# A change to a kernel

A Trainium2 kernel in Tile. Each change is traced through the code before it is run; then its result is given, and at the end why.

## The inputs

From the reference program:

~~~python
D_MODEL = 1024
BATCH = 1
SEQ = 512
DEPTH = 2
LRU_WIDTH = D_MODEL // 2
LRU_BLOCKS = 8
LRU_BLOCK = LRU_WIDTH // LRU_BLOCKS
CONV_WIDTH = 4
LRU_C = 8.0
RET_HEADS = 8
RET_DIM = 64
RET_WIDTH = RET_HEADS * RET_DIM
RET_CHUNK = 128
RET_THETA = 10000.0
AB_IN = 2 * LRU_WIDTH + 4 * RET_WIDTH
AB_OUT = LRU_WIDTH + RET_WIDTH
NSA_HEADS = 16
NSA_KV_GROUPS = 4
NSA_HEAD_DIM = 64
NSA_REP = NSA_HEADS // NSA_KV_GROUPS
KV_WIDTH = NSA_KV_GROUPS * NSA_HEAD_DIM
CMP_LEN = 32
CMP_STRIDE = 16
SLC_LEN = 64
SLC_TOPK = 16
WINDOW = 512
NSA_QBLOCK = 32
ROPE_THETA = 500000.0
ROT_DIM = NSA_HEAD_DIM // 4
NSA_IN = NSA_HEADS * NSA_HEAD_DIM + 6 * KV_WIDTH + 3 * NSA_HEADS
FFN_HIDDEN = ((8 * D_MODEL // 3 + 255) // 256) * 256
EPS = 1e-6
NEG = -1e30
BIG = 1e30
N_EVEN = (DEPTH + 1) // 2
N_ODD = DEPTH // 2
kernel_name = 'hybrid_rglru_retention_nsa'
~~~

The reference program's inputs, by name, type and shape:

~~~text
x: float32 [1, 512, 1024]
attn_norm: float32 [2, 1024]
ab_w_in: float32 [1, 1024, 3072]
conv_w: float32 [1, 4, 512]
conv_b: float32 [1, 512]
gate_a_w: float32 [1, 8, 64, 64]
gate_a_b: float32 [1, 512]
gate_x_w: float32 [1, 8, 64, 64]
gate_x_b: float32 [1, 512]
lru_lambda: float32 [1, 512]
ab_w_out: float32 [1, 1024, 1024]
nsa_w_in: float32 [1, 1024, 2608]
cmp_pe_k: float32 [1, 32, 64]
cmp_k_w1: float32 [1, 2048, 64]
cmp_k_w2: float32 [1, 64, 64]
cmp_pe_v: float32 [1, 32, 64]
cmp_v_w1: float32 [1, 2048, 64]
cmp_v_w2: float32 [1, 64, 64]
nsa_w_out: float32 [1, 1024, 1024]
ffn_norm: float32 [2, 1024]
ffn_w1: float32 [2, 1024, 2816]
ffn_w3: float32 [2, 1024, 2816]
ffn_w2: float32 [2, 2816, 1024]
final_norm: float32 [1024]
~~~

## The kernel

This version passes the check below. Parts that the changes do not touch are left out, as marked.

~~~python
from contextlib import ExitStack
from functools import partial
import numpy as np
import concourse.bass as bass
import concourse.tile as tile
from concourse import mybir
F32 = mybir.dt.float32
F32R = mybir.dt.float32r
AF = mybir.ActivationFunctionType
ALU = mybir.AluOpType
AX = mybir.AxisListType
PSUM = bass.MemoryType.PSUM
P = 128
D = 1024
S = 512
NT = S // P
KD = D // P
LW = 512
RH = 8
RD = 64
H = 16
G = 4
R = 4
DH = 64
FH = 2816
NH = FH // P
CL = 32
CS = 16
NC = (S - CL) // CS + 1
ROT = 16
EPS = 1e-6
NEG = -1e30
NSET = 6
BUFS_W = 4
class Weights:
    def __init__(self, trunk, part):
        self.trunk, self.part, self.parts = trunk, part, []
    def at(self, a, b):
        n = self.part
        i = a // n
        assert (b - 1) // n == i
        while len(self.parts) <= i:
            self.parts.append(self.trunk.next_part())
        return tuple(x[:, a - n * i:b - n * i] for x in self.parts[i])
class Trunk:
    def __init__(self, ctx, tc, a, out, dbg=None, upto=99):
        self.tc, self.nc, self.a, self.out, self.dbg, self.upto = tc, tc.nc, a, out, dbg or {}, upto
        e = ctx.enter_context
        self.const = e(tc.tile_pool(name="const", bufs=1))
        self.big = e(tc.tile_pool(name="big", bufs=13))
        self.gr = e(tc.tile_pool(name="gr", bufs=12))
        self.sm = e(tc.tile_pool(name="sm", bufs=12))
        self.wr = e(tc.tile_pool(name="wr", bufs=BUFS_W))
        self.wh = e(tc.tile_pool(name="wh", bufs=BUFS_W))
        self.wl = e(tc.tile_pool(name="wl", bufs=BUFS_W))
        self.pa = e(tc.tile_pool(name="pa", bufs=4, space=PSUM))
        self.pb = e(tc.tile_pool(name="pb", bufs=2, space=PSUM))
        self.pc = e(tc.tile_pool(name="pc", bufs=2, space=PSUM))
        self.dram = e(tc.tile_pool(name="dram", bufs=1, space=bass.MemoryType.DRAM))
# ... lines 60 to 62 left out
    def b8(self, shape, dt=F32, name="b8"):
        return self.big.tile(shape, dt, tag="b8", name=name)
    def g2(self, shape, dt=F32, name="g2"):
        return self.gr.tile(shape, dt, tag="g2", name=name)
    def s1(self, shape, name, dt=F32):
        return self.sm.tile(shape, dt, tag="sm", name=name)
    def psA(self, name):
        return self.pa.tile([P, 512], F32, tag="a", name=name)
    def psB(self, name):
        return self.pb.tile([P, 512], F32, tag="b", name=name)
    def psC(self, name):
        return self.pc.tile([P, 512], F32, tag="c", name=name)
    def tap(self, name, ap):
        if name in self.dbg:
            self.nc.sync.dma_start(self.dbg[name], ap)
    def raw(self):
        return self.wr.tile([P, 2048], F32, tag="wr", name="wr")
    def pair(self):
        return tuple(p.tile([P, 1024], F32R, tag=t, name=n) for p, t, n in ((self.wh, "wh", "whi"), (self.wl, "wl", "wlo")))
    def load(self):
        while self.sources and self.n_loaded < self.n_freed + BUFS_W:
            src, n = self.sources.pop(0)
            w = self.raw()[:, 0:n]
            self.nc.sync.dma_start(w, src)
            self.loaded.append(w)
            self.n_loaded += 1
    def freed(self):
        self.n_freed += 1
        self.load()
    def take(self):
        self.load()
        return self.loaded.pop(0)
    def split(self, x):
        n = x.shape[1]
        hi, lo = (t[:, 0:n] for t in self.pair())
        k = 2 if n > 512 else 1
        for i in range(k):
            c = slice(i * n // k, (i + 1) * n // k)
            self.nc.scalar.copy(hi[:, c], x[:, c])
        self.nc.vector.tensor_tensor(lo, x, hi.bitcast(F32), op=ALU.subtract)
        return hi, lo
    def plan(self, name, idx, n, part=1024):
        self.sources.append((self.a[name][idx], n))
        def parts():
            w = self.take()
            for c in range(0, n, part):
                yield self.split(w[:, c:min(c + part, n)])
            self.freed()
        self.streams.append(parts())
    def plan_set(self, name, idx, n):
        b11, b21, b12, b22 = (self.a[name][idx + (j,)] for j in range(4))
        self.sources += [(b, n) for b in (b11, b21, b22)]
        def both(x, more):
            for c in (slice(0, n // 2), slice(n // 2, n)):
                w = self.split(x[:, c])
                if more is not None:
                    self.nc.gpsimd.dma_start(x[:, c], more[:, c], accum_op=ALU.add)
                yield w
# ... lines 121 to 134 left out
        self.streams.append(parts())
    def prefetch(self, n):
        while self.streams and len(self.ready) < n:
            with self.tc.high_priority(offset=10):
                x = next(self.streams[0], None)
            if x is None:
                self.streams.pop(0)
            else:
                self.ready.append(x)
    def next_part(self):
        self.prefetch(1 + self.ahead)
        return self.ready.pop(0)
    def unit(self, part=1024):
        return Weights(self, part)
    def mm3(self, ps, terms, first=True, last=True, onto=False):
        mm = partial(self.nc.tensor.matmul, skip_group_check=onto)
        n = len(terms)
        for k, (ah, al, bh, bl) in enumerate(terms):
            mm(ps, ah, bh, start=(first and k == 0), stop=False)
            mm(ps, ah, bl, start=False, stop=False)
            mm(ps, al, bh, start=False, stop=(last and k == n - 1))
    def stream_t(self, HH, HL, name="ps_t"):
        w = [self.unit(), self.unit()]
        ps = [self.psA(name) for _ in range(4)]
        for i in range(4):
            for t in range(4):
                c = slice(t * P, (t + 1) * P)
                terms = []
                for k in (2 * i, 2 * i + 1):
                    wk = w[k // 4].at(k % 4 * S, (k % 4 + 1) * S)
                    if name == "ps_y":
                        terms.append((wk[0][:, c], wk[1][:, c], HH(k), HL(k)))
                    else:
                        terms.append((HH(k)[:, c], HL(k)[:, c], wk[0], wk[1]))
                self.mm3(ps[t], terms, i == 0, i == 3)
                if i == 3:
                    yield t, ps[t]
                yield 4 * i + t, None
    def new_hg(self):
        hi = [self.b8([P, 4, S], F32R, name="hgh") for _ in range(2)]
        lo = [self.b8([P, 4, S], F32R, name="hgl") for _ in range(2)]
        return hi, lo
    def put_hg(self, hg, k, h, gcol):
        nc = self.nc
        hi, lo = hg[0][k // 4][:, k % 4, :], hg[1][k // 4][:, k % 4, :]
        nc.scalar.activation(hi, h, AF.Copy, scale=gcol)
        nc.vector.scalar_tensor_tensor(lo, h, gcol, hi.bitcast(F32), op0=ALU.mult, op1=ALU.subtract)
    def new_sg(self):
        t = lambda *n: self.b8([P, *n], F32R, name="sg")
        return t(2, 4, 256), [t(4, 2, 256) for _ in range(2)], [[t(2, 4, 256) for _ in range(2)] for _ in range(2)]
    def sg_at(self, sg, n, p, c):
        i = int(n[-1])
        if n == "A11":
            return tuple(sg[0][:, z, p, c] for z in range(2))
        if n[0] == "A":
            return tuple(sg[1][z][:, p, 0 if n == "A12" else 1, c] for z in range(2))
        return tuple(sg[2][z][p // 2][:, p % 2, i - 1, c] for z in range(2))
    def put_sg(self, sg, k, h, gain):
        V, A = self.nc.vector, self.nc.scalar
        x = self.g2([P, 2, 256], name="xg")
        A.activation(x.rearrange("p t s -> p (t s)"), h, AF.Copy, scale=gain[:, k:k + 1])
        p = k // 2
        def put(hi, lo, v):
            A.copy(hi, v)
            V.tensor_tensor(lo, v, hi.bitcast(F32), op=ALU.subtract)
        if k % 2 == 0:
            self.even = x
            put(*(sg[0][:, z, p, :] for z in range(2)), x[:, 0])
            return
        x, y = self.even, x
        put(*(sg[1][z][:, p] for z in range(2)), y)
        u, v = (self.g2([P, 2, 256], name="sx") for _ in range(2))
        V.tensor_tensor(u[:, 0], x[:, 1], y[:, 1], op=ALU.subtract)
        V.tensor_tensor(u[:, 1], u[:, 0], x[:, 0], op=ALU.subtract)
        V.tensor_tensor(v[:, 0], x[:, 0], x[:, 1], op=ALU.subtract)
        V.tensor_tensor(v[:, 1], y[:, 0], u[:, 1], op=ALU.add)
        for i, w in ((0, u), (2, v)):
            put(*(sg[2][z][p // 2][:, p % 2, i:i + 2] for z in range(2)), w)
    def strassen(self, sg, n, after, last):
        nc = self.nc
        V, A = nc.vector, nc.scalar
        w = self.unit(2 * n)
        ps = {}
        rest = {}
        def keep(b, name, i, r):
            c = rest[name, i] = self.g2([P, S], name="part")[:, 0:n]
            A.activation(c, ps[b, i][:, 0:n], AF.Copy, scale=r())
        def add(b, name, i, r):
            c = rest.pop((name, i))
            V.scalar_tensor_tensor(c, ps[b, i][:, 0:n], r(), c, op0=ALU.mult, op1=ALU.add)
            after(name, i, c)
        R = lambda t: (lambda: self.rtok[:, t:t + 1])
        N = lambda t: (lambda: self.ntok[:, t:t + 1])
        for j, (b, op) in enumerate((("X", "A11"), ("Y", "A12"), ("V", "S1"), ("V", "S4"), ("X", "S2"), ("X", "S3"), ("Z", "A22"))):
# ... lines 229 to 233 left out
            for i in range(2):
                if first:
                    ps[b, i] = self.psA("ps_" + b) if b in "XV" else self.psB("ps_" + b)
                o = ps[b, i][:, 0:n]
                self.mm3(o, [self.sg_at(sg, op, p, slice(i * P, (i + 1) * P)) + w.at((j * 4 + p) * n, (j * 4 + p + 1) * n) for p in range(4)], first, True, j in (3, 4, 5))
                if j == 1:
                    add("Y", "11", i, R(i))
# ... lines 241 to 251 left out
    def stat_start(self):
        self.acc = self.const.tile([P, S], F32, tag="acc", name="acc", bufs=1)
    def stat_add(self, k, h, c=slice(0, S), last_apart=False):
        nc = self.nc
        if k == 0:
            nc.scalar.activation(self.acc[:, c], h, AF.Square)
            return
        sq = self.g2([P, S], name="sq")[:, c]
        nc.scalar.activation(sq, h, AF.Square)
        if k < KD - 1 or not last_apart:
            nc.vector.tensor_tensor(self.acc[:, c], self.acc[:, c], sq, op=ALU.add)
        return sq
    def stat_r(self, tiles=range(NT), last=None):
        nc = self.nc
        n = len(tiles)
        ps = self.psC("ps_stat")
        for j, part in enumerate([self.acc] if last is None else [self.acc, last]):
            for i, t in enumerate(tiles):
                nc.tensor.matmul(ps[:, i:i + 1], part[:, t * P:(t + 1) * P] if j == 0 else part[:, i * P:(i + 1) * P], self.ones[:, 0:1], start=(j == i == 0),
                                 stop=(i == n - 1 and (j == 1 or last is None)))
        ms = self.s1([P, NT], "ms")[:, 0:n]
        nc.vector.tensor_scalar(ms, ps[:, 0:n], 1.0 / D, EPS, op0=ALU.mult, op1=ALU.add)
        r = self.const.tile([P, NT], F32, tag="rtok", name="rtok", bufs=2)[:, 0:n]
        nc.gpsimd.tensor_tensor(r, ms, self.mhalf[:, 0:n], op=ALU.pow)
        return r
    def stat_bc(self, r):
        n = r.shape[1]
        pb = self.psC("ps_rbc")
        for t in range(n):
            self.nc.tensor.transpose(pb[:, t * P:(t + 1) * P], r[:, t:t + 1].to_broadcast([P, P]), self.ident)
        return pb[:, 0:n * P]
    def stat_rb(self, r):
        rb = self.const.tile([P, S], F32, tag="rbc", name="rbc", bufs=1)
        self.nc.scalar.copy(rb, self.stat_bc(r))
        return rb
    def setup(self):
        nc, a, c = self.nc, self.a, self.const
        self.vec = c.tile([P, 72], F32, name="vec")
        nc.scalar.dma_start(self.vec, a["vec"])
        self.ones = c.tile([P, 8], F32, name="ones")
# ... lines 292 to 295 left out
        for i in range(10):
            nc.tensor.matmul(pz[:, 0:P], z, z, start=True, stop=True)
        nc.scalar.copy(self.ones[:, 4:8], self.ones[:, 0:4])
        self.mhalf = c.tile([P, 8], F32, name="mhalf")
# ... lines 300 to 304 left out
    def setup2(self):
        nc, a, c = self.nc, self.a, self.const
        self.ident = c.tile([P, P], F32, name="ident")
        nc.sync.dma_start(self.ident, a["ident"])
        self.tab = c.tile([P, a["tab"].shape[1]], F32, name="tab")
# ... lines 310 to 314 left out
        def take(n):
            nonlocal o
            t = self.tab[:, o:o + n]
            o += n
            return t
# ... lines 320 to 333 left out
    def softplus(self, behind):
        nc = self.nc
        V = nc.vector
        t = lambda n: self.const.tile([P, 4], F32, name="sp_" + n)
# ... lines 338 to 346 left out
        V.tensor_tensor(s2, s, s, op=ALU.mult)
        terms = 9
        V.memset(acc, 1.0 / (2 * terms + 1))
        for j in range(terms - 1, -1, -1):
            V.tensor_tensor(acc, acc, s2, op=ALU.mult)
            V.tensor_scalar(acc, acc, 1.0 / (2 * j + 1), None, op0=ALU.add)
# ... lines 353 to 359 left out
    def layer0(self):
        nc, a = self.nc, self.a
        V, A, Q, T = nc.vector, nc.scalar, nc.gpsimd, nc.tensor
        for u in range(2, 12):
            self.plan("w0t", u, 2048)
        for u in range(4):
            self.plan("w0o", u, 2048)
        self.setup()
        hg = self.new_hg()
        HH = lambda k: hg[0][k // 4][:, k % 4, :]
        HL = lambda k: hg[1][k // 4][:, k % 4, :]
# ... lines 371 to 387 left out
        self.setup2()
        px = [self.psA("ps_x") for _ in range(3)] + [self.psB("ps_x")]
        for k in range(KD):
            wh, wl = (w[:, (k % 2) * S:(k % 2 + 1) * S] for w in wx[k // 2])
            for m in range(4):
                c = slice(m * P, (m + 1) * P)
                T.matmul(px[m], wh[:, c], HH(k), start=(k == 0), stop=False)
                T.matmul(px[m], wl[:, c], HH(k), start=False, stop=False)
                T.matmul(px[m], wh[:, c], HL(k), start=False, stop=(k == KD - 1))
            if k == KD - 2:
                r = self.stat_r()
        rb = self.stat_rb(r)
        self.prefetch(2)
        xc = self.b8([P, 4, S], name="xc")
        tt = self.b8([P, 4, S], name="tt")
        iv = self.b8([P, 4, S], name="iv")
        for m in range(4):
# ... lines 405 to 410 left out
            for ax, dst, bias in ((0, tt, self.gab), (1, iv, self.gxb)):
                pg = self.psC("ps_gate")
                T.matmul(pg, self.gw[m // 2][:, m % 2, ax, :], c, start=True, stop=True)
                last = A.activation(dst[:, m, :], pg, AF.Sigmoid, bias=bias[:, m:m + 1])
        sp4, sp8 = self.softplus(last_c)
        rdec = {}
        for nm, dec in (("q", self.qdec), ("k", self.kdec)):
            t = self.const.tile([P, NT, RH], F32, name="rdec_" + nm)
# ... lines 419 to 421 left out
        def project(nm):
            dst = tok[nm] = self.b8([P, NT, S], name="tok_" + nm)
            turns = []
            for t, ps in self.stream_t(HH, HL):
# ... lines 426 to 428 left out
                if nm in "vg":
                    with self.tc.high_priority(offset=60):
                        A.activation(dst[:, t, :], ps, AF.Copy if nm == "v" else AF.Silu, scale=r[:, t:t + 1])
                else:
                    e = self.g2([P, S], name="e_qk")
                    with self.tc.high_priority(offset=60):
# ... lines 435 to 471 left out
        for _ in steps:
# ... lines 473 to 476 left out
        for m, ps in self.stream_t(HH, HL, "ps_y"):
# ... lines 478 to 485 left out
        for _ in project("g"):
# ... lines 487 to 492 left out
        self.stat_start()
        w = [self.unit() for _ in range(4)]
        def part(m, z):
            oh, ol = ret if z else (lruH, lruL)
            o = (m % 2 * 8 + 4 * z) * P
            self.mm3(ps[m], [w[m // 2].at(o + k * P, o + k * P + P) + (oh[:, k, :], ol[:, k, :]) for k in range(4)], z == 0, z == 1)
        ps = {}
        for m in range(8):
            if m == 0:
                for n in range(4):
                    ps[n] = self.psA("ps_f")
                    part(n, 0)
            if m > 3:
                ps[m] = self.psA("ps_f")
                part(m, 0)
            part(m, 1)
# ... lines 509 to 514 left out
    def retention_core(self, tok):
        nc = self.nc
        V, A, Q, T = nc.vector, nc.scalar, nc.gpsimd, nc.tensor
        zs = None
        for t in range(NT):
# ... lines 520 to 529 left out
            for p in range(4):
                for par in range(2):
                    rows = slice(par * RD, (par + 1) * RD)
                    T.matmul(pss[par][:, p * P:(p + 1) * P], tr["k"][rows, p, :], tr["q"][rows, p, :], start=True, stop=True)
            for ps in pss:
                sx = self.g2([P, 4, P], name="sT")
                V.tensor_tensor(sx, ps.rearrange("p (a b) -> p a b", a=4), self.tri.unsqueeze(1).broadcast_to([P, 4, P]), op=ALU.mult)
                sT.append(sx)
            po = self.psB("ps_o")
            first = True
            if zs is not None:
                for p in range(4):
                    T.matmul(po[:, p * P:(p + 1) * P], tr["q"][:, p, :], zs[:, p, :], start=first, stop=False)
                    first = False
            for h in range(RH):
                T.matmul(po[:, h * RD:(h + 1) * RD], sT[h % 2][:, h // 2, :], vt[:, h * RD:(h + 1) * RD], start=first, stop=(h == RH - 1))
                first = False
            if t < NT - 1:
                pz = self.psC("ps_z")
                for p in range(4):
                    T.matmul(pz[:, p * P:(p + 1) * P], kt[:, p * P:(p + 1) * P], vt[:, p * P:(p + 1) * P], start=True, stop=True)
                zp, zs = zs, self.g2([P, 4, P], name="zs")
                V.tensor_tensor(zs, pz.rearrange("p (a b) -> p a b", a=4), self.bd.unsqueeze(1).broadcast_to([P, 4, P]), op=ALU.mult)
# ... lines 553 to 569 left out
    def retention_out(self, o, g):
        nc = self.nc
        V, A, Q, T = nc.vector, nc.scalar, nc.gpsimd, nc.tensor
# ... lines 573 to 584 left out
    def after(self, inst, dep):
        self.tc.add_manual_dep(
            getattr(inst, "ins", inst), getattr(dep, "ins", dep).name,
            mybir.DependencyInfo(mybir.DependencyClass.NoSync, mybir.DependencyReason.DATA), reason="table order")
    def plan_ffn(self, layer):
        for ph in range(3):
            for j in range(2):
                if ph < 2:
                    self.plan_set("wff%d" % layer, (2 * ph + j,), 2048)
                else:
                    self.plan_set("wfg%d" % layer, (j,), 1536)
            for j in range(2):
                if ph < 2:
                    self.plan("w2a%d" % layer, 2 * ph + j, 2048)
                else:
                    self.plan("w2b%d" % layer, j, 1536)
            for j in range(2):
                if ph < 2:
                    self.plan("w2c%d" % layer, 2 * ph + j, 2048)
                else:
                    self.plan("w2d%d" % layer, j, 1536, 768)
    def ffn(self, layer, sg, gain_next, want_hg=True):
        nc = self.nc
        V, A, Q, T = nc.vector, nc.scalar, nc.gpsimd, nc.tensor
# ... lines 609 to 612 left out
        def flush(j):
            while later and later[0][0] <= j:
                later.pop(0)[1]()
        for ph in range(3):
            gs = []
            for q in range(2):
                n = S if ph < 2 else 3 * P
                nj = n // P
                g = [self.b8([P, 4, S], F32R, name="g" + x) for x in "hl"]
                gs.append((g, nj))
                vals = {}
                def turn(t, v, g=g, nj=nj):
                    pt = self.psC("ps_tr")
                    for j in range(nj):
                        T.transpose(pt[:, j * P:(j + 1) * P], v[:, j * P:(j + 1) * P], self.ident)
                    p4 = pt[:, 0:nj * P].rearrange("p (j c) -> p j c", j=nj)
                    hi, lo = (x[:, 0:nj, t * P:(t + 1) * P] for x in g)
                    A.copy(hi, p4)
                    V.tensor_tensor(lo, p4, hi.bitcast(F32), op=ALU.subtract)
                def after(name, i, c):
                    if name[1] == "2":
                        A.activation(c, c, AF.Silu)
                    t = 2 * (name[0] == "2") + i
                    if t not in vals:
                        vals[t] = c
                        return
                    u = vals.pop(t)
                    V.tensor_tensor(c, c, u, op=ALU.mult)
                    later.append((6 if t < 2 else 8, partial(turn, t, c)))
                def before(j):
                    if j == 1 and self.rtok is None:
                        self.rtok = self.stat_r()
                        self.ntok = self.const.tile([P, NT], F32, tag="ntok", name="ntok", bufs=2)
                        V.tensor_scalar(self.ntok, self.rtok, -1.0, None, op0=ALU.mult)
                    flush(j)
# ... lines 648 to 656 left out
            def part(ps, q, first, last, w, c=slice(0, S)):
                (gh, gl), n = gs[q]
                self.mm3(ps, [w(j) + (gh[:, j, c], gl[:, j, c]) for j in range(n)], first, last)
            def done(m, ps):
                hm = h[m // 4][:, m % 4, :]
                V.tensor_tensor(hm, ps, hm, op=ALU.add)
                if ph == 2:
                    if want_hg:
                        self.put_hg(hn, m, hm, gain_next[:, m:m + 1])
                    self.stat_add(m, hm)
                    if not want_hg:
                        A.activation(hm, hm, AF.Copy, scale=self.gain[4][:, m:m + 1])
            flush(7)
            w = [self.unit(), self.unit()]
            ps = [self.psA("ps_2") for _ in range(4)]
            nj = [gs[q][1] for q in range(2)]
            at = lambda w, i: w.at(i * P, i * P + P)
            for m in range(4):
                part(ps[m], 0, True, False, lambda j: at(w[0], m * nj[0] + j))
                if m == 2:
                    flush(99)
            for m in range(4):
                part(ps[m], 1, False, True, lambda j: at(w[1], m * nj[1] + j))
                done(m, ps[m])
            w = self.unit(sum(nj) * P)
            for m in range(4, 8):
                if ph == 2 and not want_hg and m >= 6:
                    tail.append((m, h[m // 4][:, m % 4, :]))
                    continue
                p2 = self.psA("ps_2")
                for q in range(2):
                    part(p2, q, q == 0, q == 1, lambda j: at(w, (m - 4) * sum(nj) + q * nj[0] + j))
                done(m, p2)
        late = iter(())
        for c in (slice(0, S // 2), slice(S // 2, S)) if tail else ():
            for m, hm in tail:
                ps = self.psB("ps_2")[:, c]
                for q in range(2):
                    part(ps, q, q == 0, q == 1, lambda j: at(w, (m - 4) * sum(nj) + q * nj[0] + j), c)
                    if q == 0 or m == 6:
                        next(late, 0)
                V.tensor_tensor(hm[:, c], ps, hm[:, c], op=ALU.add)
                last = self.stat_add(m, hm[:, c], c, True)
                A.activation(hm[:, c], hm[:, c], AF.Copy, scale=self.gain[4][:, m:m + 1])
            for _ in late:
                pass
            late = self.final(c, last)
        for _ in late:
            pass
        return hn
    def rope(self, x, n, cos, sin):
        V, Q = self.nc.vector, self.nc.gpsimd
        hf = ROT // 2
        cs, sn = (t.unsqueeze(1).unsqueeze(1).broadcast_to([P, n, 2, hf]) for t in (cos, sin))
        t = self.g2([P, 2, n, 2, hf], name="rope")
        c, s = t[:, 0], t[:, 1]
        v = x[:, :, 0:ROT].rearrange("p n (z d) -> p n z d", z=2)
        V.tensor_tensor(c, v, cs, op=ALU.mult)
        V.tensor_tensor(s, v, sn, op=ALU.mult)
        V.tensor_tensor(v[:, :, 0], c[:, :, 0], s[:, :, 1], op=ALU.subtract)
        V.tensor_tensor(v[:, :, 1], c[:, :, 1], s[:, :, 0], op=ALU.add)
    def twice(self, dst, src, scale):
        self.nc.scalar.activation(dst, src.unsqueeze(2).broadcast_to(list(dst.shape)), AF.Copy, scale=scale)
    def load_gates(self):
        nc = self.nc
        raw = self.g2([P, KD, 48], name="wg_raw")
        nc.sync.dma_start(raw, self.a["w1g"].rearrange("p (k c) -> p k c", k=KD))
        self.wg = [self.g2([P, 4, 96], F32R, name="wg") for _ in range(2)]
        for i, w in enumerate(self.wg):
            x = raw[:, 4 * i:4 * i + 4]
            nc.scalar.copy(w[:, :, 0:48], x)
            nc.vector.tensor_tensor(w[:, :, 48:96], x, w[:, :, 0:48].bitcast(F32), op=ALU.subtract)
    def layer1(self, hg):
        nc, a, tc = self.nc, self.a, self.tc
        V, A, Q, T = nc.vector, nc.scalar, nc.gpsimd, nc.tensor
        self.identr = self.const.tile([P, P], F32R, name="identr")
        A.copy(self.identr, self.ident)
        self.triNeg = self.const.tile([P, P], F32R, name="triNeg")
        A.copy(self.triNeg, self.tneg)
        hdram = self.dram.tile([KD, P, S], F32, name="hdram")
# ... lines 737 to 740 left out
        c2 = self.const.tile([P, 2, DH + 16], F32, name="cw2")
        nc.gpsimd.dma_start(c2, a["cw2"])
        pes_all = self.const.tile([P, 2, DH], F32, name="pes")
        def pe_weights(x):
            t = self.b8([P, 16, DH], name="pew")
            self.after(V.tensor_tensor(t, cw[:, x], c2[:, x, DH:DH + 16].unsqueeze(2).broadcast_to([P, 16, DH]), op=ALU.mult), mark)
            w = pes_all[:, x]
            self.after(V.tensor_reduce(w, t.rearrange("p m d -> p d m"), axis=AX.X, op=ALU.add), mark)
            return w
        def pe_bias(x):
            pb = self.psC("ps_cb")
            T.matmul(pb[0:DH, 0:1], pes[x], self.ones[:, 0:1], start=True, stop=True)
            cb = self.s1([P, 1], "cb")
            A.copy(cb[0:DH], pb[0:DH, 0:1])
            return cb
        HH = lambda k: hg[0][k // 4][:, k % 4, :]
        HL = lambda k: hg[1][k // 4][:, k % 4, :]
        wg = lambda k: self.wg[k // 4][:, k % 4, :]
        ps = self.psA("ps_g")
        for k in range(KD):
            T.matmul(ps[0:96, :], wg(k), HH(k), start=(k == 0), stop=(k == KD - 1))
            if k < KD - 1:
                T.matmul(ps[0:48, :], wg(k)[:, 0:48], HL(k), start=False, stop=False)
            if k == KD - 2:
                T.matmul(ps[0:48, :], wg(KD - 1)[:, 0:48], HL(KD - 1), start=False, stop=False)
        gf = self.g2([P, S], name="gf")
        A.copy(gf[0:96, :], ps[0:96, :])
        first = self.stream_t(HH, HL)
        for _ in range(4):
# ... lines 770 to 774 left out
        gate = self.const.tile([P, NT, 48], F32, name="gate")
        p4 = pt[:, 0:NT * 96].rearrange("p (t z c) -> p t z c", t=NT, z=2)
        A.copy(gate, p4[:, :, 0])
        V.tensor_tensor(gate, p4[:, :, 1], gate, op=ALU.add)
        for t in range(NT):
            A.activation(gate[:, t, :], gate[:, t, :], AF.Sigmoid, scale=r[:, t:t + 1])
        r8 = self.const.tile([P, NT], F32, name="r8")
        mark = V.tensor_scalar(r8, r, DH ** -0.5, None, op0=ALU.mult)
        pes = [pe_weights(x) for x in range(2)]
        T2 = [self.b8([P, G, S], name="t2") for _ in range(2)]
        KH, KL = ([self.b8([P, 2, 2, S], F32R, name="k" + n) for _ in range(2)] for n in "hl")
        VV = []
        deferred = []
        now = 0
        def flush(lag=3):
            nonlocal now
            now += 1
            while deferred and deferred[0][0] <= now - lag:
                deferred.pop(0)[1]()
        for t, ps in first:
# ... lines 795 to 802 left out
            def turn(t=t, kvs=kvs):
                for x in range(2):
                    pt = self.psC("ps_tr")
                    for g in range(G):
                        T.transpose(pt[:, g * P:(g + 1) * P], kvs[x][:, g * P:(g + 1) * P], self.ident)
                    p4 = pt.rearrange("p (g c) -> p g c", g=G)
                    (A.copy if x else V.tensor_copy)(T2[x][0:DH, :, t * P:(t + 1) * P], p4[0:DH])
                    s0 = 1 if t == 0 else 0
                    A.copy(T2[x][DH:P, :, t * P + s0 - 1:(t + 1) * P - 1], p4[DH:P, :, s0:])
            deferred.append((now, turn))
        def compress():
            cbias = [pe_bias(x) for x in range(2)]
            for x in range(2):
# ... lines 816 to 826 left out
                p2 = self.psC("ps_c2")
                T.matmul(p2[:, 0:DH], hid[0:DH], c2[0:DH, x, 0:DH], start=True, stop=True)
                if x:
                    vc = self.const.tile([P, G, P], F32R, tag="rbc", name="vc", bufs=1)
                    A.activation(vc.rearrange("p g c -> p (g c)"), self.tab[:, 0:G * P], AF.Copy, scale=0.0)
                    for g in range(G):
                        rows = slice(32 * g, 32 * g + 32)
                        A.copy(vc[rows, g, 0:DH], p2[rows, 0:DH])
                        V.tensor_tensor(vc[rows, g, DH:P], p2[rows, 0:DH], vc[rows, g, 0:DH].bitcast(F32), op=ALU.subtract)
                    continue
                kc = self.g2([P, 2, DH], name="kc")
# ... lines 838 to 841 left out
                kc2 = self.const.tile([P, G, 2, 32], F32R, name="kc2")
                p3 = pt[:, 0:P].rearrange("p (g n) -> p g n", g=G)
                A.copy(kc2[:, :, 0], p3)
                V.tensor_tensor(kc2[:, :, 1], p3, kc2[:, :, 0].bitcast(F32), op=ALU.subtract)
            return kc2, vc
        for b in range(2):
            vv = self.b8([P, NT, G, P], F32R, name="vv")
            for t, ps in self.stream_t(HH, HL):
                if ps is None:
                    flush()
                    if b == 0 and t == 9:
                        kc2, vc = compress()
                    continue
                ks = self.g2([P, G, 2, DH], name="ks")
                self.twice(ks, ps[:, 0:G * DH].rearrange("p (g d) -> p g d", g=G), r[:, t:t + 1])
                self.rope(ks.rearrange("p g z d -> p (g z) d"), 2 * G, self.pcos[:, t, :], self.psin[:, t, :])
                kf = ks.rearrange("p g z d -> p (g z d)")
                vp = ps[:, G * DH:].rearrange("p (g d) -> p g d", g=G)
                vh, vl = vv[:, t, :, 0:DH], vv[:, t, :, DH:P]
                A.activation(vh, vp, AF.Copy, scale=r[:, t:t + 1])
                V.scalar_tensor_tensor(vl, vp, r[:, t:t + 1], vh.bitcast(F32), op0=ALU.mult, op1=ALU.subtract)
                def turn(b=b, t=t, kf=kf):
                    pt = self.psC("ps_tr")
                    for g in range(G):
                        T.transpose(pt[:, g * P:(g + 1) * P], kf[:, g * P:(g + 1) * P], self.ident)
                    p4 = pt.rearrange("p (g c) -> p g c", g=G)
                    for gp in range(2):
                        dh, dl = (x[gp][:, b, :, t * P:(t + 1) * P] for x in (KH, KL))
                        A.copy(dh, p4[:, 2 * gp:2 * gp + 2])
                        V.tensor_tensor(dl, p4[:, 2 * gp:2 * gp + 2], dh.bitcast(F32), op=ALU.subtract)
                deferred.append((now, turn))
            VV.append(vv)
        halves = ((2, 3), (1, 0))
        QS = {t: self.b8([P, H, P], F32R, name="qs") for t in halves[0]}
        qlate = self.b8([P, 2, H, DH], name="qlate")
        stacked = set()
        def stack(t, qf, c):
            pt = self.psC("ps_tr")
            for p in range(4):
                T.transpose(pt[:, p * P:(p + 1) * P], qf[:, p * P:(p + 1) * P], self.ident)
            p4 = pt.rearrange("p (g c) -> p g c", g=4)
            for par in range(2):
                hi, lo = (slice(0, DH), slice(DH, P))[::1 - 2 * par]
                hs = QS[t][:, 8 * c + par:8 * c + 8:2, :]
                A.copy(hs[hi], p4[hi])
                V.tensor_tensor(hs[lo], p4[hi], hs[hi].bitcast(F32), op=ALU.subtract)
            stacked.add((t, c))
        def by_tile(w, ts):
            for t in ts:
                ps = self.psA("ps_t")
                cc = slice(t * P, (t + 1) * P)
                for k0 in range(0, KD, 2):
                    self.mm3(ps, [(HH(k)[:, cc], HL(k)[:, cc]) + w[k // 4].at(k % 4 * S, (k % 4 + 1) * S) for k in (k0, k0 + 1)], k0 == 0, k0 == KD - 2)
                    yield t, None
                flush(0)
                yield t, ps
        def queries(c, tiles):
            for t, ps in tiles:
                if ps is None:
                    if c == 0:
                        flush()
                    yield
                    continue
                late = t in halves[1]
                qt = qlate[:, halves[1].index(t), 8 * c:8 * c + 8, :] if late else self.g2([P, 8, DH], name="qt")
                A.activation(qt, ps.rearrange("p (h d) -> p h d", h=8), AF.Copy, scale=r8[:, t:t + 1])
                self.rope(qt, 8, self.pcos[:, t, :], self.psin[:, t, :])
                if not late:
                    deferred.append((now, lambda t=t, qt=qt: stack(t, qt.rearrange("p h d -> p (h d)"), c)))
                yield
            if c:
                flush(0)
        for _ in queries(0, self.stream_t(HH, HL)):
            pass
        fill = queries(1, by_tile([self.unit(), self.unit()], halves[0] + halves[1]))
        OH, OL = ([self.b8([P, 4, S], F32R, name="o" + n) for _ in range(2)] for n in "hl")
        self.attention(QS, stack, stacked, qlate, halves, KH, KL, VV, kc2, vc, gate, OH, OL, fill)
        for u in range(4):
            self.plan("w1o", u, 2048)
        self.plan_ffn(1)
        h = self.h = [self.b8([P, 4, S], name="h") for _ in range(2)]
        for k in range(KD):
            nc.sync.dma_start(h[k // 4][:, k % 4, :], hdram[k])
        hn = self.new_sg()
        self.stat_start()
        for m in range(KD):
            if m % 2 == 0:
                w = self.unit()
            ps = self.psA("ps_p")
            self.mm3(ps, [w.at((m % 2 * 8 + k) * P, (m % 2 * 8 + k + 1) * P) + (OH[k // 4][:, k % 4, :], OL[k // 4][:, k % 4, :]) for k in range(8)])
            hm = h[m // 4][:, m % 4, :]
            V.tensor_tensor(hm, ps, hm, op=ALU.add)
            self.put_sg(hn, m, hm, self.gain[3])
            self.stat_add(m, hm)
        self.tap("h2", h[0])
        return hn
    def attention(self, QS, stack, stacked, qlate, halves, KH, KL, VV, kc2, vc, gate, OH, OL, fill):
        nc = self.nc
        V, A, Q, T = nc.vector, nc.scalar, nc.gpsimd, nc.tensor
        cmp_pt = {}
        out_ps = {}
        def compressed(i):
            while not {(i, 0), (i, 1)} <= stacked:
                yield
            q = QS[i]
            pc = self.g2([P, H, 32], name="pcmp")
            pr = pc.rearrange("p (r g) n -> p r g n", g=G)
            mask = self.cmask[:, i:i + 1, :].unsqueeze(1).broadcast_to([P, R, 2, 32])
            for half in range(2):
                ps = self.psA("ps_s")
                ph = ps.rearrange("p (r g z n) -> p r g z n", r=R, g=2, z=2)
                for h in range(8 * half, 8 * half + 8):
                    g, r = h // R, h % R
                    T.matmul(ph[:, r, g % 2], q[:, h, :], kc2[:, g], start=True, stop=True)
                    if h % 4 == 3:
                        yield
                dst = pr[:, :, 2 * half:2 * half + 2, :]
                V.tensor_tensor(dst, ph[:, :, :, 0, :], mask, op=ALU.add)
                V.tensor_tensor(dst, ph[:, :, :, 1, :], dst, op=ALU.add)
                yield
            mx = self.s1([P, H], "mx")
            V.tensor_reduce(mx, pc, axis=AX.X, op=ALU.max)
            yield
            Q.tensor_tensor(pc, pc, mx.unsqueeze(2).broadcast_to([P, H, 32]), op=ALU.subtract)
            yield
            A.activation(pc, pc, AF.Exp)
            yield
            sc = self.s1([P, H], "sc")
            V.tensor_reduce(sc, pc, axis=AX.X, op=ALU.add)
            V.reciprocal(sc, sc)
            gv = gate[:, i, :].rearrange("p (g r b) -> p b r g", g=G, r=R)
            s3 = sc.rearrange("p (r g) -> p r g", r=R)
            V.tensor_tensor(s3, s3, gv[:, 0], op=ALU.mult)
            if i == 0:
                V.tensor_scalar(sc, sc, self.vis0, None, op0=ALU.mult)
            yield
            Q.tensor_tensor(pc, pc, sc.unsqueeze(2).broadcast_to([P, H, 32]), op=ALU.mult)
            yield
            yield
            pt = self.psC("ps_tr")
            pcf = pc.rearrange("p h n -> p (h n)")
            for r in range(R):
                T.transpose(pt[:, r * P:(r + 1) * P], pcf[:, r * P:(r + 1) * P], self.ident)
            ch, cl = (self.g2([P, S], F32R, name="pc" + n) for n in "hl")
            A.copy(ch, pt)
            V.tensor_tensor(cl, pt, ch.bitcast(F32), op=ALU.subtract)
            cmp_pt[i] = ch, cl
            yield
        def late(t):
            QS[t] = self.b8([P, H, P], F32R, name="qs")
            for c in range(2):
                stack(t, qlate[:, halves[1].index(t), 8 * c:8 * c + 8, :].rearrange("p h d -> p (h d)"), c)
                yield
        class Unit:
            pass
        def make(i, g, bs):
            u = Unit()
            u.i, u.g, u.bs, u.nk, u.n = i, g, bs, (i + 1) * P, len(bs)
            u.heads = [(u, r) for r in range(R)]
            u.blocks = [(u, b, j) for b in range(u.n) for j in range(i + 1)]
            return u
        def head_s(u, r):
            if r == 0:
                u.p = self.probs().rearrange("p (r b x) -> p r b x", r=R, b=u.n)
                u.rs = self.sm.tile([P, R, u.n], F32, tag="rs", name="rs")
                u.kh, u.kl = (x[u.g // 2][:, u.bs[0]:u.bs[-1] + 1, u.g % 2, 0:u.nk] for x in (KH, KL))
            h = R * u.g + r
            ps = self.psA("ps_s")
            u.ps = ps[:, 0:u.n * u.nk].rearrange("p (b x) -> p b x", b=u.n)
            q = QS[u.i][:, h, :]
            T.matmul(u.ps, q, u.kh, start=True, stop=False)
            T.matmul(u.ps, q, u.kl, start=False, stop=False)
            T.matmul(u.ps[:, :, u.i * P:u.nk], self.identr, self.triNeg.unsqueeze(1).broadcast_to([P, u.n, P]), start=False, stop=True)
        def head_m(u, r):
            u.nm = self.sm.tile([P, 2], F32, tag="nm", name="nm")
            V.tensor_reduce(u.nm[:, 0:u.n], u.ps, axis=AX.X, op=ALU.max, negate=True)
        def head_e(u, r):
            for b in range(u.n):
                A.activation(u.p[:, r, b, 0:u.nk], u.ps[:, b, :], AF.Exp, bias=u.nm[:, b:b + 1], accum_out=u.rs[:, r, b:b + 1])
        def norm(u):
            gb = gate[:, u.i, :].rearrange("p (h b) -> p h b", b=3)[:, R * u.g:R * u.g + R, u.bs[0] + 1:u.bs[-1] + 2]
            V.reciprocal(u.rs, u.rs)
            Q.tensor_tensor(u.rs, u.rs, gb, op=ALU.mult)
        def scale(u, r):
            for b in range(u.n):
                x = u.p[:, r, b, 0:u.nk]
                Q.tensor_tensor(x, x, u.rs[:, r, b:b + 1].broadcast_to([P, u.nk]), op=ALU.mult)
        def block_t(u, b, j):
            u.pt = self.psC("ps_tr")
            for r in range(R):
                T.transpose(u.pt[:, r * P:(r + 1) * P], u.p[:, r, b, j * P:(j + 1) * P], self.ident)
            u.th, u.tl = (self.g2([P, S], F32R, name="pt" + n) for n in "hl")
        def block_hi(u, b, j):
            A.copy(u.th, u.pt)
        def block_lo(u, b, j):
            V.tensor_tensor(u.tl, u.pt, u.th.bitcast(F32), op=ALU.subtract)
            u.last = u.th, u.tl
        def block_v(u, b, j, th, tl):
            br = u.bs[b]
            k = (u.i, u.g)
            if br == 0 and j == 0:
                out_ps[k] = self.psB("ps_o")
            T.matmul(out_ps[k], VV[br][:, j, u.g, :], th, start=(br == 0 and j == 0), stop=False)
            T.matmul(out_ps[k], VV[br][:, j, u.g, :], tl, start=False, stop=False)
            if br == 1 and j == u.i:
                while u.i not in cmp_pt:
                    advance()
                ch, cl = cmp_pt[u.i]
                T.matmul(out_ps[k], vc[:, u.g, :], ch, start=False, stop=False)
                T.matmul(out_ps[k], vc[:, u.g, :], cl, start=False, stop=True)
        def finish(i, g):
            po = out_ps.pop((i, g))
            up = self.g2([P, S], name="up")
            A.copy(up[0:DH], po[DH:P])
            yield
            o = self.g2([P, 2, P], name="o")
            p5, u5 = (x.rearrange("p (k z c) -> p k z c", k=2, z=2) for x in (po, up))
            for par in range(2):
                V.tensor_tensor(o[par * DH:(par + 1) * DH], p5[0:DH, :, par, :], u5[0:DH, :, par, :], op=ALU.add)
            yield
            c = slice(2 * (g % 2), 2 * (g % 2) + 2)
            oh, ol = (x[g // 2][:, c, i * P:(i + 1) * P] for x in (OH, OL))
            A.copy(oh, o)
            yield
            Q.tensor_tensor(ol, o, oh.bitcast(F32), op=ALU.subtract)
            yield
        tiles = halves[0] + halves[1]
        units = [make(i, g, bs) for i in tiles for g in range(G) for bs in (((0,), (1,)) if i >= 2 else ((0, 1),))]
        side = [compressed(tiles[0])]
        def advance():
            if side and next(side[0], 0) == 0:
                side.pop(0)
                advance()
        LAG = 3
        prio = self.tc.high_priority
        pend = []
        for n in range(len(units) + LAG):
            us = units[n] if n < len(units) else None
            un = units[n - 1] if 0 <= n - 1 < len(units) else None
            uv = units[n - LAG] if n >= LAG else None
            if us is not None and us.g == us.bs[0] == 0:
                at = tiles.index(us.i)
                if at + 1 < NT:
                    t = tiles[at + 1]
                    side += ([late(t)] if t in halves[1] else []) + [compressed(t)]
            nb = len(uv.blocks) if uv else 0
            for sl in range(max(R, nb)):
                hd = us.heads[sl] if us and sl < R else None
                bl = uv.blocks[sl] if sl < nb else None
                while us and (us.i, us.g // 2) not in stacked:
                    if next(fill, 0) == 0:
                        advance()
                if hd:
                    head_s(*hd)
                if bl:
                    block_t(*bl)
                if hd:
                    with prio(offset=12):
                        head_m(*hd)
                if bl:
                    block_hi(*bl)
                if hd:
                    with prio(offset=-6):
                        head_e(*hd)
                if bl:
                    with prio(offset=-12):
                        block_lo(*bl)
                if un and sl < R:
                    if sl == 0:
                        with prio(offset=-6):
                            norm(un)
                    scale(un, sl)
                if len(pend) >= 2:
                    args = pend.pop(0)
                    block_v(*args)
                    u, b, j = args[:3]
                    if u.bs[b] == 1 and j == u.i:
                        side.insert(0, finish(u.i, u.g))
                if bl:
                    pend.append(bl + uv.last)
                for _ in range(2 if len(side) > 2 else 1):
                    advance()
                next(fill, 0)
        while pend:
            block_v(*pend.pop(0))
        while side:
            advance()
        for i, g in list(out_ps):
            for _ in finish(i, g):
                pass
    def probs(self):
        return self.wr.tile([P, 2048], F32, tag="wr", name="prob")
    def final(self, c, last):
        nc = self.nc
        n = (c.stop - c.start) // P
        t0 = c.start // P
        r = self.stat_r(range(t0, t0 + n), last)
        yield
        pb = self.stat_bc(r)
# ... lines 1141 to 1146 left out
    def run(self):
# ... lines 1148 to 1151 left out
        for u in range(10):
            self.plan("w1t", u, 2048)
        hg = self.ffn(0, hg, self.gain[2])
        self.tap("h1", self.h[0])
# ... lines 1156 to 1158 left out
        if self.upto == 2:
            return
        self.ffn(1, hg, None, want_hg=False)
def tables():
    f = np.float32
# ... lines 1164 to 1169 left out
    ang2 = (pos[:, None] * inv2).astype(f).astype(np.float64)
    tk = lambda t: t.reshape(NT, P, -1).transpose(1, 0, 2).reshape(P, -1)
    i = np.arange(P)
    tri = (i[:, None] <= i[None, :]) * 1.0
    bd = (i[:, None] // 64 == i[None, :] // 64) * 1.0
    cend = (np.arange(32) * CS + CL - 1).astype(f)
    ang3 = np.tile((cend[:, None] * inv2).astype(f).astype(np.float64), (4, 1))
# ... lines 1177 to 1184 left out
def pack(i):
# ... lines 1186 to 1189 left out
    o["xT"] = c(i["x"][0].T.reshape(KD, P, S))
    feat = lambda v: v.reshape(-1, P).T
    o["vec"] = c(np.concatenate(
        [feat(i["attn_norm"][0]), feat(i["ffn_norm"][0]), feat(i["attn_norm"][1]), feat(i["ffn_norm"][1]), feat(i["final_norm"])]
# ... lines 1194 to 1203 left out
    w = i["ab_w_in"][0]
    fm = lambda w, mk: c(w.reshape(w.shape[0] // P, P, -1, mk, P).transpose(2, 1, 3, 0, 4).reshape(w.shape[1] // P // mk, P, -1))
    tm = lambda w: c(w.reshape(2, 4, P, -1, 512).transpose(3, 0, 2, 1, 4).reshape(-1, P, 2048))
    sec = lambda n: w[:, n * 512:(n + 1) * 512]
    o["w0t"] = tm(np.concatenate([sec(n) for n in (1, 4, 2, 3, 0, 5)], axis=1))
    wo = i["ab_w_out"][0]
    o["w0o"] = fm(wo, 2)
    for l in range(2):
        a, b, w2 = i["ffn_w1"][l], i["ffn_w3"][l], i["ffn_w2"][l]
        blocks = lambda c: np.stack([v.reshape(4, 2, P, -1)[:, z, :, c].transpose(1, 0, 2).reshape(P, -1) for v, z in ((b, 0), (b, 1), (a, 0), (a, 1))])
        o["wff%d" % l] = c(np.stack([blocks(slice(512 * q, 512 * q + 512)) for q in range(4)]))
        o["wfg%d" % l] = c(np.stack([blocks(slice(2048 + 384 * q, 2432 + 384 * q)) for q in range(2)]))
        t2 = w2.reshape(NH, P, 8, P)
        w2u = lambda j, m: t2[slice(*j)][:, :, slice(*m)].transpose(1, 2, 0, 3).reshape(P, -1)
        o["w2a%d" % l] = c(np.stack([w2u((4 * q, 4 * q + 4), (0, 4)) for q in range(4)]))
        o["w2b%d" % l] = c(np.stack([w2u((16 + 3 * q, 19 + 3 * q), (0, 4)) for q in range(2)]))
        o["w2c%d" % l] = c(np.stack([w2u((8 * ph, 8 * ph + 8), (4 + 2 * q, 6 + 2 * q)) for ph in range(2) for q in range(2)]))
        o["w2d%d" % l] = c(np.stack([w2u((16, 22), (4 + 2 * q, 6 + 2 * q)) for q in range(2)]))
    w = i["nsa_w_in"][0]
    o["w1t"] = tm(np.concatenate([w[:, 1024:2560].reshape(D, 3, 512).reshape(D, -1), w[:, :1024]], axis=1))
    o["w1g"] = c(w[:, 2560:].reshape(KD, P, 48).transpose(1, 0, 2).reshape(P, -1))
    o["w1o"] = fm(i["nsa_w_out"][0], 2)
    o["cw1"] = c(np.stack([i["cmp_%s_w1" % n][0].reshape(2, 8, P, DH).transpose(2, 1, 0, 3).reshape(P, 16, DH) for n in "kv"], axis=1))
    c2 = np.zeros((P, 2, DH + 16), f)
    for x, n in enumerate("kv"):
# ... lines 1229 to 1232 left out
def kernel(**inputs):
    import concourse.bacc as bacc
    from concourse.bass_utils import run_bass_kernel_spmd
    arrays = pack(inputs)
    nc = bacc.Bacc("TRN2", target_bir_lowering=False, num_devices=1)
    a = {n: nc.dram_tensor(n, v.shape, mybir.dt.from_np(v.dtype), kind="ExternalInput").ap() for n, v in arrays.items()}
    out = nc.dram_tensor("out_0_dram", (KD, P, S), F32, kind="ExternalOutput").ap()
    with tile.TileContext(nc) as tc, ExitStack() as ctx:
        Trunk(ctx, tc, a, out).run()
    r = run_bass_kernel_spmd(nc, [arrays], core_ids=[0])
    o = np.asarray(r.results[0]["out_0_dram"]).reshape(D, S)
    return np.ascontiguousarray(o.T)[None]
~~~

## The check

Each version is built for the chip and then run in the instruction-level simulator with its race detector on. The run must end, and the outputs must be finite and agree with the reference within bounds. A version can fail by a data race, a semaphore race, a deadlock, NaN or inf, wrong values, a read of memory that it has not written, or a refusal by the build. The simulator fills memory that was never written with NaN and refuses most reads of bytes that still belong to an earlier tile. Tile gives a tile its slot at its first write; tiles of one tag take their slots in the order in which the code first writes them, while other ready work may be reordered; a deadlock over slots is found when the kernel is built. The race detector takes semaphore waits and drains, with what follows from them, as order. Queue order serves between TensorE's matmuls and transposes, except in the row-tile case below; on another engine it does not order a compute instruction's write after an earlier compute instruction's read, whatever the distance. It also counts as data races, when nothing orders them, two engines on one PSUM bank and 32-partition quadrant, reads included; two matmuls from different row tiles of one tiling mode into one bank and quadrant; and two Pool instructions in which different Q7 cores both read or both write the same 16 partitions, the cores being counted from each operand's start partition. A wait on an engine's compute instruction covers its earlier compute instructions. Most reads of SBUF or PSUM bytes last written under another tensor's name are refused, padding included.

## Change 1, to the kernel above

~~~diff
--- before.py
+++ after.py
@@ -915,20 +915,29 @@
             pass
         fill = queries(1, by_tile([self.unit(), self.unit()], halves[0] + halves[1]))
         OH, OL = ([self.b8([P, 4, S], F32R, name="o" + n) for _ in range(2)] for n in "hl")
-        self.attention(QS, stack, stacked, qlate, halves, KH, KL, VV, kc2, vc, gate, OH, OL, fill)
         for u in range(4):
             self.plan("w1o", u, 2048)
+        self.attention(QS, stack, stacked, qlate, halves, KH, KL, VV, kc2, vc, gate, OH, OL, fill)
         self.plan_ffn(1)
         h = self.h = [self.b8([P, 4, S], name="h") for _ in range(2)]
         for k in range(KD):
             nc.sync.dma_start(h[k // 4][:, k % 4, :], hdram[k])
         hn = self.new_sg()
         self.stat_start()
+        terms = lambda w, m, ks: [w.at((m % 2 * 8 + k) * P, (m % 2 * 8 + k + 1) * P) + (OH[k // 4][:, k % 4, :], OL[k // 4][:, k % 4, :]) for k in ks]
+        w = {m: self.unit() for m in (0, 2)}
+        early = [self.psA("ps_p") for _ in range(4)]
+        for m in range(4):
+            self.mm3(early[m], terms(w[m - m % 2], m, range(6)), True, False)
         for m in range(KD):
-            if m % 2 == 0:
-                w = self.unit()
-            ps = self.psA("ps_p")
-            self.mm3(ps, [w.at((m % 2 * 8 + k) * P, (m % 2 * 8 + k + 1) * P) + (OH[k // 4][:, k % 4, :], OL[k // 4][:, k % 4, :]) for k in range(8)])
+            if m < 4:
+                ps = early[m]
+                self.mm3(ps, terms(w[m - m % 2], m, range(6, 8)), False, True)
+            else:
+                if m % 2 == 0:
+                    w[m] = self.unit()
+                ps = self.psA("ps_p")
+                self.mm3(ps, terms(w[m - m % 2], m, range(8)))
             hm = h[m // 4][:, m % 4, :]
             V.tensor_tensor(hm, ps, hm, op=ALU.add)
             self.put_sg(hn, m, hm, self.gain[3])
@@ -1077,6 +1086,8 @@
         pend = []
         for n in range(len(units) + LAG):
             us = units[n] if n < len(units) else None
+            if n == len(units):
+                self.prefetch(3)
             un = units[n - 1] if 0 <= n - 1 < len(units) else None
             uv = units[n - LAG] if n >= LAG else None
             if us is not None and us.g == us.bs[0] == 0:
~~~

### Trace

**Step 1. The diff, hunk by hunk.**
- Hunk 1a: four `plan("w1o", u, 2048)` calls move ahead of `self.attention(...)`. They touch `sources`, `streams`, and through `load`/`split` the tags `wr`, `wh`, `wl` (4 slots each).
- Hunk 1b: the output projection opens four PSUM tiles `early` (tag `a`, 4 slots), accumulates `k` 0..5 for `m` 0..3, then `k` 6..7. It touches `w`, `OH`, `OL`.
- Hunk 2: `self.prefetch(3)` at `n == len(units)` inside `attention`, touching `wr`, `wh`, `wl`, `ready`.

**Step 2. Projection values.** For `m < 4`, the first call is `mm3(..., True, False)` over `range(6)` and the second `mm3(..., False, True)` over `range(6, 8)`. That is 18 matmuls, the first with `start`, then 6 more, the last with `stop`: 24 as before. Each output is [128,512] F32, 2 KiB, one bank per tile. Four groups lie in four banks, so no `start` clears another group's bits; the Trainium skill's PSUM page bounds that clear to one bank. Values hold.

**Step 3. Weight columns of the projection.** For `m` 0 and 1, `w[0].at` covers columns 0..1023 and 1024..2047, parts 0 and 1; `m` 2 and 3 use `w[2]` the same way. The assertion `(b - 1) // n == i` holds, since each 128-column slice stays in one part. Calls to `next_part` come in order `m` = 0, 1, 2, 3, then 4 to 7, which matches the stream order. Four parts stay live until the second `mm3`; that is exactly 4 `wh` slots and needs no fifth. A fifth split may wait, but the finishing matmuls read parts already held. Four `early` banks fill tag `a`, and `m = 4` waits for `early[0]`, read by `V.tensor_tensor(hm, ps, hm...)` earlier in code. No cycle here.

**Step 4. Who else uses tag `wr`?** `raw()` takes `self.wr.tile([P, 2048], F32, tag="wr", name="wr")` and `probs()` takes the same tag with name `prob`. Each attention unit needs one `prob`, first written in `head_e` and last read by `block_t` three units later (`LAG = 3`). So attention wants about four live slots, which is the whole tag. Before the change `sources` was empty after the last w1t unit, so no raw competed. Does the early plan put raws between the probs?

**Step 5. When the w1o loads are issued.** The w1t units number 10: `first` uses 0 and 1, the two `b` loops 2..5, `queries(0)` 6 and 7, `fill` 8 and 9. `fill` is a generator, so units 8 and 9 are mostly consumed inside `attention`. `load` runs `while self.sources and self.n_loaded < self.n_freed + BUFS_W`, so as long as sources exist, four raws are loaded and unfreed. `parts` is partly left out in `plan_set`, but the one in `plan` is printed: `take`, two yields (2048 / 1024), then `freed()` when resumed. Once unit 8 is freed, the outstanding raws are unit 9 plus w1o 0, 1, 2. Once unit 9 is freed, they are w1o 0..3.

**Step 6. The first trips of `fill`.** `by_tile` calls `w[0].at` for k 0..3 and `w[1].at` for k 4..7, fetching parts 8.0, 8.1, 9.0, 9.1 at four successive steps of its first tile. One `next(fill, 0)` runs per `sl`, so by the end of unit 0 (four `sl`) all four are fetched. `prob` 0 was already written at `sl` 0. The value of `self.ahead` is in a left-out line, so both cases are counted.

**Step 7. `ahead` of 1 or more.** With `ahead` = 1, fetching 9.1 calls `prefetch(2)`, which resumes unit 9, calls `freed()`, loads w1o 3 and starts w1o 0; a larger `ahead` resumes unit 9 at an earlier fetch. Tag order in `wr` is then prob 0, w1o 0, 1, 2, 3, prob 1. Those four raws and prob 0 precede prob 1 in a 4-slot tag. Slot for w1o 3 comes from prob 0 at best, and prob 1 needs a w1o raw to be released.

A raw is released only after both its halves are split. `ahead` = 1 splits only w1o 0.0 there; half 0.1 is traced at `self.prefetch(3)`, after the last unit. With larger `ahead` more halves are traced early, but every w1o split needs a fifth `wh` slot while 8.0, 8.1, 9.0 and 9.1 are held, whatever its place in the code.

**Step 8. Can that split run early as ready work?** The `wh` slots hold 8.0, 8.1, 9.0, 9.1, and `by_tile` reads all four for every tile in the order 2, 3, 1, 0. None is released before tile 0's matmuls. Each tile takes five `fill` steps, so tile 0's `ps_t` comes at about step 16, in unit 3 or 4. That `ps_t` is in tag `a`, written after the `ps_s` tiles of units 1, 2 and 3: twelve tiles through 4 slots. The `ps_s` of unit 1 is read by `head_e`, which writes prob 1.

So prob 1 waits for a w1o split, the split for tile 0's matmuls, those for tag `a`, and tag `a` for `head_e` of unit 1. The cycle closes. Reordering cannot break it, because each link is a slot or data dependence.

**Step 9. `ahead` of 0.** Then unit 9 is not resumed until `prefetch(3)`. Freeing 7 and 8 loads w1o 0, 1, 2 in between. Their splits are all traced after the last unit, and the `wh` slots would again become free only once `fill` has drained. Three slots are pinned and one remains: prob 1 needs prob 0's last `block_t`, at unit 3. Those transposes need prob 0, its `scale` and tag `c`; the intervening `stack(2, 1)` and `stack(3, 1)` need only `ps_t` of tiles 2 and 3, written in unit 0. This case may crawl on with one slot rather than lock up at once, though later `compressed` tiles in tags `a` and `c` leave little margin. So step 7's result is not proven for every `ahead`. A field named `ahead` added to 1 in `next_part` points to at least 1.

**Step 10. `prefetch(3)` itself.** It sits after the last `prob` is written, so it helps only once attention has ended; it comes too late for the raws already loaded.

**Step 11. Weighing.** Values, banks and column indices of the projection check out. The raws of w1o share the 4-slot `wr` tag with the probabilities and are loaded by `freed()` early in attention, with no split able to run before `fill` ends. With any look-ahead this is a cycle over slots that the build would find. The forecast is a deadlock, with the left-out `ahead` as the doubt.

Verdict before the run: it deadlocks (chance of passing: 17 in 100).

### Result

The version deadlocked.

~~~text
DeadlockException: Deadlock detected!
Tile whi_5439 (needed by I-5441, InstTensorCopy from kernel.py::101) is waiting for a slot of tag 'wh' of pool 'wh' (bufs=4); all of that tag's slots are held by whi_5302, whi_5331, whi_5360, whi_5420.
Tile prob_5497 (needed by I-5505, InstActivation from kernel.py::1029) is waiting for a slot of tag 'wr' of pool 'wr' (bufs=4); all of that tag's slots are held by wr_5431, wr_5433, wr_5435, wr_5437.
Tile ps_s_5554 (needed by I-5555, InstMatmult from kernel.py::1021) is waiting for a slot of tag 'a' of pool 'pa' (bufs=4); all of that tag's slots are held by ps_s_5499, ps_s_5513, ps_s_5526, ps_s_5539.
If the tiles on a line above must be live at the same time, raise bufs= for their tag or give some of them another tag.
  line 1251, in kernel: with tile.TileContext(nc) as tc, ExitStack() as ctx:
~~~

## Trying a fix

Steps 5 and 7 found this fault: wr_5431 to wr_5437 are the four early w1o loads, whi_5439 their first split, and the four held whi tiles the query weights. But the starved prob_5497 is unit 0's, as fill takes four steps before its first head_s.

~~~diff
--- before.py
+++ after.py
@@ -916,6 +916,4 @@
         fill = queries(1, by_tile([self.unit(), self.unit()], halves[0] + halves[1]))
         OH, OL = ([self.b8([P, 4, S], F32R, name="o" + n) for _ in range(2)] for n in "hl")
-        for u in range(4):
-            self.plan("w1o", u, 2048)
         self.attention(QS, stack, stacked, qlate, halves, KH, KL, VV, kc2, vc, gate, OH, OL, fill)
         self.plan_ffn(1)
@@ -1088,4 +1086,6 @@
             us = units[n] if n < len(units) else None
             if n == len(units):
+                for u in range(4):
+                    self.plan("w1o", u, 2048)
                 self.prefetch(3)
             un = units[n - 1] if 0 <= n - 1 < len(units) else None
~~~

At n == len(units) every prob is written, so the four raws queue behind the last probabilities, whose remaining transposes need no weight. The query weights are then finished with, and three splits fit the four wh slots. Remaining risk lies in the projection: look-ahead may trace a fifth split while four parts stay live, but the finishing matmuls need only held parts and the four early banks. No cycle shows, though left-out lines leave some doubt. Chance of passing: 88 in 100.

The patched version passed the check.

The run confirms that the cycle is gone; the patched version was not run on a chip. The patch cures the fault for the check and keeps the early matmuls and `prefetch(3)`, neither tested alone. It gives up loading w1o before the last unit. A tag for the raws apart from `prob` would be another place, if space allows. "fill takes four steps" is false: the fifth calls `flush(0)`. That the held whi tiles are query weights is likely, as the split-ahead count is left out.

## Why change 1 failed

Deciding rule, from the check's text: tiles of one tag get their slots in the order in which the code first writes them. `queries(0, ...)` leaves its last turns deferred, so `(2, 0)` is not stacked when `attention` starts, and `fill` runs until the `flush(0)` of its fifth step, before any `head_s`. With w1o already planned, the loads of those steps stand ahead of the first probability. Before the change, all four plans stood after `attention`, so no w1o raw could stand ahead of a `prob`.

On a chip. The build stops while the instructions are being ordered, so no program exists and nothing reaches a chip.

The trace in hindsight. Steps 7 and 8 decided it: w1o raws in `wr`, splits waiting on `wh`, `wh` on tile 0, tag `a` on the exponentials. The starved tile was misnamed.

Step 6, "`prob` 0 was already written at `sl` 0": the `while` loop takes five `fill` steps first. Step 7's order "prob 0, w1o 0, 1, 2, 3, prob 1" is therefore wrong; the raws precede prob 0. Step 5's loading of w1o 0, 1, 2 ahead of 3 did not occur; the ids show four together, so step 7's "loads w1o 3" fails with it. Step 8, "in unit 3 or 4": fill step 16 is the eleventh after those five, in unit 2, so tile 0's `ps_t` comes behind the `ps_s` of units 0 and 1 and three of unit 2, not behind those of "units 1, 2 and 3: twelve tiles"; and the blocked exponentials are likely unit 0's, not unit 1's.

Steps 7 and 9 rested on the unseen `ahead`; a w1o split that precedes the first `prob` settles that look-ahead existed.

Step 10 was right that `prefetch(3)` sits behind the last `prob`, but its "helps only once attention has ended" is false: the transposes and output matmuls of the last `LAG` units are traced after that call. The patched version plans w1o at that same place.

To carry over. When weight loads are planned earlier in a kernel whose raw tiles share a tag with other tiles, list that tag's first writes in code order, including generator steps run before the loop body. Then check that each raw's release does not depend on work behind the tile it blocks.
